# A change to a kernel

A Trainium2 kernel in raw Bass. Each change is traced through the code before it is run; then its result is given, and at the end why.

## The inputs

From the reference program:

~~~python
D_MODEL = 1024
BATCH = 1
SEQ = 256
DEPTH = 1
CHUNK = 64
D_MIX = D_MODEL
GM_GROUPS = 8
GM_GROUP_DIM = 64
GM_WIDTH = GM_GROUPS * GM_GROUP_DIM
GM_BLOCK = 128
DN_HEADS = 4
DN_HEAD_DIM = 128
DN_WIDTH = DN_HEADS * DN_HEAD_DIM
DN_CONV = 4
D_IN = 2 * GM_WIDTH + 4 * DN_WIDTH + 2 * DN_HEADS
D_FF = 2816
EPS = 1e-6
DEPTH_2 = 2
HEAD_DIM = 64
FOX_HEADS = 8
FOX_WIDTH = FOX_HEADS * HEAD_DIM
POOL_GROUPS = 4
POOL_WINDOWS = (2, 4, 8, 16)
POOL_WIDTH = D_MODEL - FOX_WIDTH
POOL_GROUP_DIM = POOL_WIDTH // POOL_GROUPS
Q_BLOCK = 128
IN_COLS = 4 * FOX_WIDTH + FOX_HEADS + POOL_WIDTH
SPLITS = (FOX_WIDTH, 2 * FOX_WIDTH, 3 * FOX_WIDTH, 4 * FOX_WIDTH, 4 * FOX_WIDTH + FOX_HEADS)
RWKV_HEADS = D_MODEL // HEAD_DIM
DECAY_LORA = 64
AAA_LORA = 64
MV_LORA = 32
GATE_LORA = 160
D_FF_2 = -(-(8 * D_MODEL) // (3 * 256)) * 256
RMS_EPS = 1e-6
GN_EPS = 64e-5
N_EVEN = (DEPTH_2 + 1) // 2
N_ODD = DEPTH_2 // 2
_drawn_inputs = setup_inputs
def setup_inputs(seed=0):
    out = dict(first_inputs(seed))
    for name, value in second_inputs(seed + 1).items():
        if name != "x":
            out[name + "_2"] = value
    return out
def setup_inputs(seed=0):
    import zlib
    import numpy as np
    out = dict(_drawn_inputs(seed))
    spreads = {}
    factors = {'gm_ln_b': 6.432,
     'hy_q_gain_2': 4.054,
     'hy_k_gain_2': 4.273,
     'rw_k_k_2': 6.054,
     'rw_ln_b_2': 6.831}
    for name, (base, spread) in spreads.items():
        noise = np.random.default_rng([zlib.crc32(name.encode()), seed]).standard_normal(out[name].shape)
        drawn = base * np.exp(spread * noise) if base else spread * noise
        out[name] = __import__('jax').numpy.asarray(drawn.astype(out[name].dtype))
    for name, factor in factors.items():
        out[name] = (out[name] * factor).astype(out[name].dtype)
    return out
~~~

## The kernel

This version passes the check below. Parts that the changes do not touch are left out, as marked.

~~~python
import itertools
from contextlib import ExitStack
import numpy as np
import concourse.bass as bass
from concourse import mybir
P = 128
TOK = 256
TT = TOK // P
D = 1024
KT = D // P
FF = 2816
GROUPS = FF // 256
CHUNK_COLS = 2048
RAW = 3
SPLIT = 3
# ... lines 16 to 46 left out
STAGES = [("ffn", 0), ("mix1", 0), ("ffn", 1), ("rms", 0), ("fox", 0), ("ffn", 2), ("rwkv", 0), ("ffn", 3)]
# ... lines 48 to 54 left out
def lay_out_chunk(name, a):
    kind, f, j = name
    ffn = {0: ("ffn1_w_gate", "ffn1_w_up", "ffn1_w_down", 0), 1: ("ffn2_w_gate", "ffn2_w_up", "ffn2_w_down", 0),
           2: ("ffn_w_gate_2", "ffn_w_up_2", "ffn_w_down_2", 0), 3: ("ffn_w_gate_2", "ffn_w_up_2", "ffn_w_down_2", 1)}
    if kind in ("gate", "up", "down"):
# ... lines 60 to 65 left out
    if kind == "lora":
# ... lines 67 to 69 left out
        if j == 1:
            tail = g1[:, P:].reshape(KT, P, 32).transpose(1, 0, 2).reshape(P, 256)
            top = np.concatenate([a["rw_w2_2"][0], a["rw_a2_2"][0]], 0)
# ... lines 73 to 106 left out
    cols, at = [], {}
    n = 0
    for name, m in parts.items():
        at[name] = n
# ... lines 111 to 149 left out
def build(nc, stream, consts, vectors, x_in, rows, kept_x, out):
    names = stream_plan(STAGES)
    CH = {name: c for c, name in enumerate(names)}
    NCH = len(names)
    PLAIN = {c for name, c in CH.items()
# ... lines 155 to 157 left out
    USE = {c: place for place, c in enumerate(use_order)}
    SLOT = {c: c % SPLIT for c in range(NCH)}
# ... lines 160 to 162 left out
        SLOT[CH[name]] = (CH[("w_out", 0, 3)] + free) % SPLIT
    LOWS = list(itertools.accumulate(int(c not in PLAIN) for c in range(NCH)))
    ctx = ExitStack()
    with ctx:
        def sb(name, shape, dt=F32):
            return ctx.enter_context(nc.sbuf_tensor(name, shape, dt))
        def sem(name):
            return ctx.enter_context(nc.semaphore(name))
        raw = sb("raw", [P, RAW, CHUNK_COLS])
        whi = sb("whi", [P, SPLIT, CHUNK_COLS], F32R)
        wlo = sb("wlo", [P, SPLIT, CHUNK_COLS], F32R)
# ... lines 174 to 182 left out
        with ExitStack() as below:
            f_both = below.enter_context(nc.sbuf_tensor("f_both", [P, 2, KT, TOK], F32R))
            f_hi, f_lo = f_both[:, 0, :, :], f_both[:, 1, :, :]
            below.enter_context(nc.sbuf_tensor("between", [P, H_AT - 2 * KT * TOK], F32))
            hhi = below.enter_context(nc.sbuf_tensor("hhi", [P, KT, TOK], F32R))
            hlo = below.enter_context(nc.sbuf_tensor("hlo", [P, KT, TOK], F32R))
        arena = sb("arena", [P, ARENA])
        psum = ctx.enter_context(nc.psum_tensor("psum", [P, 8, 512], F32))
# ... lines 191 to 210 left out
        S = {}
        def s(name):
            if name not in S:
                S[name] = sem(name)
            return S[name]
# ... lines 216 to 220 left out
        x_ready = S["x_ready"]
        high_made, low_made, chunk_used = S["high_made"], S["low_made"], S["chunk_used"]
# ... lines 223 to 234 left out
        def high(eng, c, i=None):
            loaded, slot = 16 * (c // RAW + 1), SLOT[c]
            used = max((USE[b] + 1 for b in range(c) if SLOT[b] == slot and b not in PLAIN), default=0)
            eng.wait_ge(raw_loaded[c % RAW], loaded if i is None else loaded + 32 * i)
            if used > 0:
                eng.wait_ge(chunk_used, used if i is None else used + 6 * i)
            if names[c] == FOX_NARROW:
                nc.scalar.activation(eight_columns(whi[:, slot, :]), eight_columns(raw[:, c % RAW, :]), ACT.Copy).then_inc(high_made, 1)
            else:
                nc.scalar.activation(whi[:, slot, :], raw[:, c % RAW, :], ACT.Copy).then_inc(high_made, 1)
        x_base = {}
# ... lines 246 to 250 left out
        class Highs:
            def __init__(self, eng):
                self.eng, self.next = eng, 0
            def upto(self, c):
                while self.next <= min(c, NCH - 1):
                    if self.next not in PLAIN:
                        high(self.eng, self.next)
                    self.next += 1
        def three_passes(out, w_hi, w_lo, h_hi, h_lo, weights_stand, start, stop, skip=False):
            if weights_stand:
                nc.tensor.matmul(out, w_hi, h_hi, start=start, stop=False, skip_group_check=skip)
                nc.tensor.matmul(out, w_hi, h_lo, start=False, stop=False, skip_group_check=skip)
                return nc.tensor.matmul(out, w_lo, h_hi, start=False, stop=stop, skip_group_check=skip)
            nc.tensor.matmul(out, h_hi, w_hi, start=start, stop=False, skip_group_check=skip)
            nc.tensor.matmul(out, h_hi, w_lo, start=False, stop=False, skip_group_check=skip)
            return nc.tensor.matmul(out, h_lo, w_hi, start=False, stop=stop, skip_group_check=skip)
# ... lines 267 to 275 left out
        def ffn_columns(slot, banks, wait=None):
            for j in range(2):
                for k in range(KT):
                    if wait and j == 0:
                        wait(k)
                    mm = ffn_tile(slot, banks[j], k, j)
            return mm
        def columns_out(slot, bank, hi=hhi, lo=hlo, halves=(0, 1), wait=None):
            for j in halves:
                for k in range(KT):
                    if wait and j == 0:
                        wait(k)
# ... lines 288 to 294 left out
        def tokens_out(slot, bank, hi=hhi, lo=hlo, n=256, halves=(0, 1), order=range(KT), wait=None, between=None):
            for m in halves:
                for k in order:
                    if wait and m == 0:
                        wait(k)
                    if between:
                        between(m, k)
                    w = (slice(None), slot, slice(k * 256, k * 256 + n))
                    t = (slice(None), k, slice(m * P, m * P + P))
                    mm = three_passes(psum[:, bank, m * 256:m * 256 + n], whi[w], wlo[w], hi[t], lo[t],
                                      False, k == order[0], k == order[-1])
            return mm
# ... lines 307 to 321 left out
        for st_, n_ in norm_of.items():
# ... lines 323 to 336 left out
        def mean_squares(eng, n, stage):
# ... lines 338 to 340 left out
            for i, part in enumerate(pieces(stage)):
                eng.wait_ge(x_ready, 4 * (stage - 1) + i + 1)
# ... lines 343 to 358 left out
        def halves_scalar(eng, n, stage, gain, h=hhi, amid=None):
            base = 4 * (stage - 1)
            def square(i, ready, to):
                m, half = HALVES[i]
                cols = slice(half * 512, half * 512 + 512)
                eng.wait_ge(x_ready, ready + i + 1)
# ... lines 365 to 375 left out
            first = base - 4 if rms else base
# ... lines 377 to 406 left out
        def halves_vector(eng, n, stage, gain, R):
# ... lines 408 to 424 left out
            else:
# ... lines 426 to 429 left out
                for m, half in HALVES:
                    xs = x[:, m, half * 512:half * 512 + 512]
                    nc.vector.scalar_tensor_tensor(out=xs, in0=xs, scalar=stat[:, 12 + m:13 + m],
                                                   in1=fin[:, half * 512:half * 512 + 512], op0=ALU.mult, op1=ALU.mult)\
                        .then_inc(x_ready, 1)
# ... lines 435 to 445 left out
        def scale_row(eng, n, R, bank):
            eng.wait_ge(s("r_spread"), spread_at[n])
            nc.vector.tensor_copy(R, psum[:, bank, 0:TOK]).then_inc(S["rms_scale"], 1)
# ... lines 449 to 452 left out
        def turn_half(eng, n, ready, i):
            m, half = HALVES[i]
            eng.wait_ge(x_ready, ready + i + 1)
# ... lines 456 to 459 left out
        def first_plain_tiles(eng, name, n, h, tiles, spread=None):
# ... lines 461 to 481 left out
        def right_half(eng, c, g, which, i=None, f=0):
            more = lambda v, k: v if i is None else v + k * i
            eng.wait_ge(chunk_used, more(c + 1, 6))
# ... lines 485 to 487 left out
        def pieces_scalar(eng, n, stage, highs):
            gain = VEC_AT[NORMS[n]]
            def square(j):
                if stage:
                    eng.wait_ge(x_ready, 4 * (stage - 1) + j + 1)
# ... lines 493 to 516 left out
            else:
                eng.wait_ge(S["x_loaded"], 16)
                for c in range(2):
                    for j in range(4):
# ... lines 521 to 527 left out
                        nc.scalar.activation(whi[:, c, cols], raw[:, c, cols], ACT.Copy).then_inc(s("first_high"), 1)
# ... lines 529 to 539 left out
        def pieces_vector(eng, n, stage, factor):
# ... lines 541 to 547 left out
            def first_low(c, j):
# ... lines 549 to 552 left out
                if j == 3:
                    eng.wait_ge(s("first_low"), 4 * c + 4)
                    nc.vector.tensor_copy(stat[:, 58:59], stat[:, 62:63]).then_inc(low_made, 1)
# ... lines 556 to 565 left out
            else:
                for j in range(4):
                    first_low(1, j)
                eng.wait_ge(chunk_used, CH[("gate", 0, 0)] + 1)
# ... lines 570 to 590 left out
        def turn_piece(eng, n, stage, j):
            if stage:
                eng.wait_ge(x_ready, 4 * (stage - 1) + j + 1)
            else:
                eng.wait_ge(S["x_loaded"], 16)
            for k in (2 * j, 2 * j + 1):
                for m in range(TT):
                    at = (k % 2) * 256 + m * P
                    mm = nc.tensor.transpose(psum[:, TURN_BANK[j], at:at + P], x[:, m, k * P:(k + 1) * P], const("ident"))
            mm.then_inc(S["turned"], 1)
# ... lines 601 to 607 left out
        def ffn_tensor(eng, f, n, stage):
# ... lines 609 to 611 left out
            def step(kind, c, g, start=False, stop=False, i=None):
                b, slot, more = g % 2, c % SPLIT, lambda v, k: v if i is None else v + k * i
                eng.wait_ge(low_made, more(LOWS[c], 6))
                if kind == "gate":
# ... lines 616 to 619 left out
                    ffn_columns(slot, GATE_BANKS).then_inc(chunk_used, 1)
                if kind == "up":
                    if g:
                        eng.wait_ge(product, GROUPS * f + more(g, 2))
                    ffn_columns(slot, UP_BANKS).then_inc(chunk_used, 1)
                if kind == "down":
# ... lines 626 to 637 left out
                    mm.then_inc(chunk_used, 1)
# ... lines 639 to 651 left out
            if stage:
                eng.wait_ge(low_made, LOWS[c0])
# ... lines 654 to 661 left out
            mm.then_inc(chunk_used, 1)
# ... lines 663 to 665 left out
            else:
                ffn_columns(1, UP_BANKS, wait=lambda k: eng.wait_ge(s("first_low"), 4 + k // 2 + 1)).then_inc(chunk_used, 1)
# ... lines 668 to 677 left out
        def ffn_scalar(eng, f, highs):
# ... lines 679 to 684 left out
            def act_highs(c, g, i=None):
                more = lambda v, k: v if i is None else v + k * i
                eng.wait_ge(product, GROUPS * f + more(g + 1, 2))
                if g >= 2:
                    eng.wait_ge(chunk_used, more(c, 6))
# ... lines 690 to 692 left out
            def group(c, g, i=None):
                if i is None:
                    highs.upto(c + 3)
# ... lines 696 to 701 left out
                elif g < GROUPS - 1:
                    highs.upto(c + 4)
                right_half(eng, c + 1, g, 1, i, f)
                act_highs(c, g, i)
                if i is None:
                    highs.upto(c + 5)
                else:
                    high(eng, c + 5, i)
            highs.upto(c0 + 2)
# ... lines 711 to 713 left out
            highs.upto(c0 + 3)
            right_half(eng, c0 + 1, 0, 1, f=f)
            act_highs(c0, 0)
            highs.upto(c0 + 4)
# ... lines 718 to 725 left out
        def ffn_vector(eng, f, n, next_lows=None):
# ... lines 727 to 729 left out
            def group(c, g, i=None):
                more = lambda v, k: v if i is None else v + k * i
                b = g % 2
                if (f, g) != (0, 0):
                    eng.wait_ge(chunk_used, more(c + 1, 6))
# ... lines 735 to 740 left out
                eng.wait_ge(chunk_used, more(c + 2, 6))
# ... lines 742 to 760 left out
            for piece, (m, half) in enumerate(HALVES):
                if piece == 3:
                    eng.wait_ge(chunk_used, c0 + 33)
                else:
                    eng.wait_ge(s("ffn_out"), 3 * f + piece + 1)
                xs = x[:, m, half * 512:half * 512 + 512]
                nc.vector.scalar_tensor_tensor(out=xs, in0=psum[:, down_bank(f, m, half), :], scalar=stat[:, 6 + m:7 + m],
                                               in1=xs, op0=ALU.mult, op1=ALU.add).then_inc(x_ready, 1)
# ... lines 769 to 777 left out
        def bank2(b):
            return psum[:, b, :].rearrange("p (a n) -> p a n", a=2)
        bank_read = {6: s("bank_read6"), 7: s("bank_read7")}
        PROJ = {}
        for name_ in names:
            if name_[0] in ("w_in", "hy_w_in", "rw") and name_ != FOX_NARROW:
                PROJ[name_] = len(PROJ)
        def proj_bank(name):
            return 6 + PROJ[name] % 2
        def plain_loaded(eng, c):
            eng.wait_ge(raw_loaded[c % RAW], 16 * (c // RAW + 1))
        def plain_columns(slot, bank, h, wait=None, parts=range(4)):
            for part in parts:
                j = part // 2
                for k in range(4 * (part % 2), 4 * (part % 2) + 4):
                    if wait and j == 0:
                        wait(k)
                    mm = nc.tensor.matmul(psum[:, bank, j * 256:(j + 1) * 256], raw[:, slot, k * 256 + j * P:k * 256 + j * P + P],
                                          h[:, k, :], start=k == 0, stop=k == KT - 1)
            return mm
        def plain_tokens(slot, bank, h, wait=None, n=256, parts=range(4), between=None):
            for part in parts:
                m = part // 2
                for k in range(4 * (part % 2), 4 * (part % 2) + 4):
                    if wait and m == 0:
                        wait(k)
                    if between:
                        between(m, k)
                    mm = nc.tensor.matmul(psum[:, bank, m * 256:m * 256 + n], h[:, k, m * P:m * P + P],
                                          raw[:, slot, k * 256:k * 256 + n], start=k == 0, stop=k == KT - 1)
            return mm
        def project(eng, name, form, **kw):
            c, q = CH[name], PROJ[name]
            if c in PLAIN:
                plain_loaded(eng, c)
            else:
                eng.wait_ge(low_made, LOWS[c])
            if q >= 2:
                eng.wait_ge(bank_read[6 + q % 2], q // 2)
            form(c % RAW if c in PLAIN else c % SPLIT, 6 + q % 2, **kw).then_inc(chunk_used, 1)
        def quarter(eng, name, form, part, h):
            c, q = CH[name], PROJ[name]
            if part == 0:
                plain_loaded(eng, c)
                if q >= 2:
                    eng.wait_ge(bank_read[6 + q % 2], q // 2)
            mm = form(c % RAW, 6 + q % 2, h, parts=(part,))
            if part == 3:
                mm.then_inc(chunk_used, 1)
        def projected(eng, name):
            eng.wait_ge(chunk_used, USE[CH[name]] + 1)
# ... lines 829 to 862 stand in the diff
        cin = area(MORE_AT + 2048, 2, 260)
        Dm, LTm, ATm = (area(512 * k, 8, 64) for k in range(3))
        TTm = area(2048, 8, 64)
        Tb, TTb, Xb, LTb, LTb_now = (area(at, 8, 32) for at in (1536, 1792, 2560, 2816, 5680))
        ngB = area(5168, 8, 64)
        sq = area(3120, 8, 256)
        qkv = area(7216, 12, 256)
        ktok = area(10288, 2, 512)
        vtok = area(11312, 2, 512)
# ... lines 872 to 914 left out
        def mix1_scalar(eng, highs, st):
            n, stage = norm_of[st], STAGES.index(st)
# ... lines 917 to 932 left out
            def silu(order, j):
# ... lines 934 to 936 left out
                else:
                    eng.wait_ge(bank_read[proj_bank(W_IN(j))], PROJ[W_IN(j)] // 2 + 1)
                nc.scalar.activation(qkv[:, t:t + 2, :], qkv[:, t:t + 2, :], ACT.Silu).then_inc(s("m1_silu"), 1)
                if t < 8:
                    eng.wait_ge(S["m1_silu"], order + 1)
# ... lines 942 to 957 left out
            nc.scalar.activation(hhi[:, :, :], hs, ACT.Copy).then_inc(s("m1_sp_high"), 1)
            highs.upto(CH[W_IN(9)])
# ... lines 960 to 963 left out
            highs.upto(CH[W_IN(2)])
            silu(4, 8)
            highs.upto(CH[W_IN(3)])
# ... lines 967 to 969 left out
            def gelu(j, to):
                projected(eng, W_IN(j))
                read(nc.scalar.activation(to, bank2(proj_bank(W_IN(j))), ACT.Gelu_apprx_tanh), W_IN(j))
# ... lines 973 to 980 left out
            def gate(j):
                projected(eng, W_IN(j))
                at, made = (j - 10) * 256, bank2(proj_bank(W_IN(j)))
# ... lines 984 to 987 left out
            highs.upto(CH[("w_out", 0, 0)])
            gelu(2, va[:, :, 0:256])
            highs.upto(CH[W_IN(10)])
            from_state(1)
            gelu(3, va[:, :, 256:512])
            highs.upto(CH[("w_out", 0, 1)])
            from_state(2)
            gate(10)
            highs.upto(CH[("w_out", 0, 2)])
# ... lines 997 to 1007 left out
            def high_a(j):
                eng.wait_ge(s("m1_gated"), j + 1)
                nc.scalar.activation(hhi[:, 2 * j:2 * j + 2, :], yraw[:, 2 * j:2 * j + 2, :], ACT.Copy).then_inc(s("m1_yhi"), 1)
            high_a(0)
            for b in range(2):
                eng.wait_ge(s("m1_oturned"), b + 1)
                nc.scalar.activation(hhi[:, 4 + 2 * b:6 + 2 * b, :], bank2(1 + b), ACT.Copy).then_inc(s("m1_yhi"), 1)
            gelu(1, yraw[:, 2:4, :])
            high_a(1)
        def mix1_vector(eng, st):
# ... lines 1018 to 1041 left out
            def first_conv():
                eng.wait_ge(bank_read[6], 1)
# ... lines 1044 to 1084 left out
            eng.wait_ge(bank_read[proj_bank(W_IN(12))], 1)
# ... lines 1086 to 1134 left out
            nc.vector.tensor_tensor(hlo[:, :, :], hs, hhi[:, :, :].bitcast(F32), ALU.subtract).then_inc(s("m1_pads_low"), 1)
# ... lines 1136 to 1194 left out
            for j in (2, 3):
                eng.wait_ge(bank_read[proj_bank(W_IN(j))], PROJ[W_IN(j)] // 2 + 1)
# ... lines 1197 to 1213 left out
            def gate_gains():
                for j in (10, 11):
                    eng.wait_ge(bank_read[proj_bank(W_IN(j))], PROJ[W_IN(j)] // 2 + 1)
# ... lines 1217 to 1234 left out
            def gated(j):
                name = W_IN(j)
                eng.wait_ge(bank_read[proj_bank(name)], PROJ[name] // 2 + 1)
# ... lines 1238 to 1240 left out
            def low_a(j):
                eng.wait_ge(s("m1_yhi"), 3 * j + 1)
                k = slice(2 * j, 2 * j + 2)
                nc.vector.tensor_tensor(hlo[:, k, :], yraw[:, k, :], hhi[:, k, :].bitcast(F32), ALU.subtract).then_inc(s("m1_ylo"), 1)
            gated(0)
            low_a(0)
            for b in range(2):
                eng.wait_ge(S["m1_yhi"], b + 2)
                nc.vector.tensor_tensor(hlo[:, 4 + 2 * b:6 + 2 * b, :], bank2(1 + b), hhi[:, 4 + 2 * b:6 + 2 * b, :].bitcast(F32),
                                        ALU.subtract).then_inc(s("m1_ylo"), 1)
            gated(1)
            low_a(1)
        def mix1_tensor(eng, st):
# ... lines 1254 to 1266 left out
            first_plain_tiles(eng, W_IN(6), n, h_first, range(4, KT), spread=5).then_inc(chunk_used, 1)
            gate_rows(range(4, KT)).then_inc(chunk_used, 1)
# ... lines 1269 to 1274 left out
            first_scaled = lambda slot, bank, h, parts: plain_columns(slot, bank, h, lambda k: eng.wait_ge(S["h_low"], 8 * n + k + 1), parts)
# ... lines 1276 to 1284 left out
            def split_quarter(j, part, of_tokens):
                name = W_IN(j)
                c, q = CH[name], PROJ[name]
                if part == 0:
                    eng.wait_ge(s("m1_pads_low"), 2)
                    eng.wait_ge(low_made, LOWS[c])
                    eng.wait_ge(bank_read[6 + q % 2], q // 2)
                mm = quarter_out(SLOT[c], 6 + q % 2, part, of_tokens)
                if part == 3:
                    mm.then_inc(chunk_used, 1)
# ... lines 1295 to 1315 left out
                nc.tensor.matmul(psum[r, 0, :], const("upto")[r, r], ngB[r, :, :], start=True, stop=False, skip_group_check=True)
# ... lines 1317 to 1486 left out
            columns(1, 1)
            columns(1, 2)
            eng.wait_ge(s("m1_on"), 1)
            for b in range(2):
                for k in range(2):
                    for m in range(2):
                        order = const("ident", 192)[:, 64:192] if k else const("ident")
                        mm = nc.tensor.transpose(psum[:, 1 + b, k * 256 + m * P:k * 256 + m * P + P],
# ... lines 1495 to 1502 stand in the diff
                for g in range(2):
                    eng.wait_ge(s("m1_xsum"), 2 * n_ + g - 1)
                    nc.gpsimd.tensor_tensor(LTb_now[:, 4 * g:4 * g + 4, :], LTb[:, 4 * g:4 * g + 4, :],
                                            four(const(f"block{LEVELS[n_]}", 32)), ALU.mult).then_inc(s("m1_level_masked"), 1)
        fqk = area(0, 8, 256)
        fsq = area(2048, 4, 512)
        qn = area(4096, 4, 512)
        lfB = area(6144, 2, 8 * P)
# ... lines 1511 to 1530 left out
        def fox_scalar(eng, highs, st):
            n, stage = norm_of[st], STAGES.index(st)
# ... lines 1533 to 1536 left out
            def square(j):
                projected(eng, N(j))
                nc.scalar.activation(fsq[:, j, :], psum[:, proj_bank(N(j)), :], ACT.Square).then_inc(s("m2_sq"), 1)
            def amid_halves(i):
                if i == 2:
                    square(0)
                else:
                    highs.upto(CH[N(i + 1)])
# ... lines 1545 to 1556 left out
            def values(j):
                projected(eng, N(j))
                for m in range(2):
                    ins = nc.scalar.activation(fv[:, m, (j - 4) * 256:(j - 4) * 256 + 256], bank2(proj_bank(N(j)))[:, m, :],
# ... lines 1561 to 1586 left out
            highs.upto(CH[N(3)])
            square(1)
            root(1)
            highs.upto(CH[N(9)])
# ... lines 1591 to 1593 left out
            highs.upto(CH[N(4)])
            square(3)
            root(3)
            for b in range(2):
                eng.wait_ge(s("m2_turned"), b + 1)
                nc.scalar.activation(fqk[:, 2 * b:2 * b + 2, :], bank2(b), ACT.Copy,
                                     scale=vec[:, VEC_AT["q_gain"]:VEC_AT["q_gain"] + 1]).then_inc(s("m2_unit"), 1)
            highs.upto(CH[N(5)])
            highs.upto(CH[N(10)])
            values(4)
            highs.upto(CH[N(6)])
# ... lines 1605 to 1608 left out
            highs.upto(CH[N(7)])
# ... lines 1610 to 1612 left out
            highs.upto(CH[N(7)] + 1)
# ... lines 1614 to 1617 left out
            highs.upto(CH[N(7)] + 2)
            exps(5)
            copy_turned(5)
            for j in (6, 7):
                projected(eng, N(j))
                for m in range(2):
                    ins = nc.scalar.activation(fog[:, m, (j - 6) * 256:(j - 6) * 256 + 256], bank2(proj_bank(N(j)))[:, m, :],
                                               ACT.Sigmoid, scale=stat[:, 4 + m:5 + m])
                read(ins, N(j))
            eng.wait_ge(chunk_used, CH[N(7)] + 1)
            for b in range(2):
                eng.wait_ge(s("m2_pooled"), b + 1)
                for g in (2 * b, 2 * b + 1):
                    nc.scalar.activation(hhi[:, 4 + g, :], bank2(b)[:, g % 2, :], ACT.Copy,
                                         scale=vec[:, VEC_AT["pool_scale"] + g:VEC_AT["pool_scale"] + g + 1])\
                        .then_inc(s("m2_yhi"), 1)
            for b in range(2):
                eng.wait_ge(s("m2_oturned"), b + 1)
                nc.scalar.activation(hhi[:, 2 * b:2 * b + 2, :], bank2(2 + b), ACT.Copy).then_inc(s("m2_yhi"), 1)
        def fox_vector(eng, st):
            halves_vector(eng, norm_of[st], STAGES.index(st), VEC_AT["fox_gain"], R_fox)
# ... lines 1639 to 1642 left out
            def scaled_pool(j):
                projected(eng, N(j))
# ... lines 1645 to 1671 left out
            for b in range(2):
                eng.wait_ge(s("m2_turned"), b + 4)
                nc.vector.tensor_copy(fqk[:, 4 + 2 * b:6 + 2 * b, :], bank2(2 + b)).then_inc(s("m2_keys"), 1)
# ... lines 1675 to 1677 left out
            def pool_sums():
                for j in (9, 10):
                    eng.wait_ge(bank_read[proj_bank(N(j))], PROJ[N(j)] // 2 + 1)
# ... lines 1681 to 1694 left out
            def logits(u):
# ... lines 1696 to 1698 left out
                if u >= 2:
                    eng.wait_ge(s("m2_p"), sum(len(x_[1]) for x_ in UNITS[:u - 1]))
# ... lines 1701 to 1723 left out
            for m in range(2):
                for j in (6, 7):
                    eng.wait_ge(bank_read[proj_bank(N(j))], PROJ[N(j)] // 2 + 1)
# ... lines 1727 to 1738 left out
        def fox_tensor(eng, st):
# ... lines 1740 to 1747 left out
            eng.wait_ge(low_made, LOWS[c])
            for k in range(KT):
                if k == 4:
                    turn_half(eng, n, 4 * (STAGES.index(st) - 2), 3)
                    eng.wait_ge(low_made, LOWS[CH[N(8)]])
# ... lines 1753 to 1757 left out
            mm.then_inc(chunk_used, 1)
            forget(range(4, KT)).then_inc(chunk_used, 1)
# ... lines 1760 to 1767 left out
            def quarter_of(j, part):
                name = N(j)
                c, q = CH[name], PROJ[name]
                if part == 0:
                    eng.wait_ge(low_made, LOWS[c])
                    eng.wait_ge(bank_read[proj_bank(name)], q // 2)
                mm = quarter_out(c % SPLIT, proj_bank(name), part, j in (5, 6, 7))
                if part == 3:
                    mm.then_inc(chunk_used, 1)
# ... lines 1777 to 1780 left out
            eng.wait_ge(bank_read[proj_bank(N(0))], PROJ[N(0)] // 2 + 1)
            eng.wait_ge(bank_read[proj_bank(N(1))], PROJ[N(1)] // 2 + 1)
# ... lines 1783 to 1790 left out
            eng.wait_ge(bank_read[proj_bank(N(2))], PROJ[N(2)] // 2 + 1)
            eng.wait_ge(bank_read[proj_bank(N(3))], PROJ[N(3)] // 2 + 1)
# ... lines 1793 to 1822 left out
            def turn_p(u):
                eng.wait_ge(s("m2_p"), sum(len(x_[1]) for x_ in UNITS[:u + 1]))
# ... lines 1825 to 1880 left out
            out_tensor(eng, "hy_w_out", s("m2_ylo"), {4: 1, 5: 2, 6: 3, 7: 4, 0: 5, 1: 5, 2: 6, 3: 6},
                       norm_of[st] + 1, STAGES.index(st) + 1)
# ... lines 1883 to 1933 left out
        def variant_used(eng, v):
            if 1 <= v < 4:
                eng.wait_ge(s("rw_first"), v)
            else:
                eng.wait_ge(chunk_used, USE[CH[RW(FIRST_OF[v] + 3)]] + 1)
        def counted(eng, name, k, chunk):
            if k < 4:
                eng.wait_ge(s(name), 2 * k)
            else:
                eng.wait_ge(s(name), 7)
                eng.wait_ge(chunk_used, chunk + 1)
        head_rows = lambda h: slice(64 * h, 64 * h + 64)
        sum_bank = lambda c, h: 6 + (h + c) % 2
        def rwkv_scalar(eng, highs, st):
# ... lines 1948 to 1956 left out
            def root(b):
                eng.wait_ge(s("rw_sums"), b + 1)
                nc.scalar.activation(roots[:, 2 * b:2 * b + 2, :], bank2(b), ACT.Sqrt).then_inc(s("rw_root"), 1)
            for j in range(4):
                name = RW(4 + j)
                projected(eng, name)
                read(nc.scalar.activation(kx[:, 2 * j:2 * j + 2, :], bank2(proj_bank(name)), ACT.Copy), name)
# ... lines 1964 to 1978 left out
            for k in range(8):
# ... lines 1980 to 1982 left out
                nc.scalar.activation(sw[:, k, :], bank2(2 + b)[:, k % 2, :], ACT.Sigmoid, bias=V_AT("w0", k)).then_inc(s("rw_sig"), 1)
                nc.scalar.activation(aa[:, k, :], bank2(4 + b)[:, k % 2, :], ACT.Sigmoid, bias=V_AT("a0", k)).then_inc(s("rw_sig"), 1)
            for j in range(4):
                name = RW(j)
                highs.upto(CH[name] + 2)
                projected(eng, name)
                eng.wait_ge(s("rw_kx"), 4)
                read(nc.scalar.activation(rr[:, 2 * j:2 * j + 2, :], bank2(proj_bank(name)), ACT.Copy), name)
# ... lines 1991 to 1998 left out
            def copy_values(j):
                name = RW(8 + j)
                highs.upto(CH[name] + 2)
                projected(eng, name)
                read(nc.scalar.activation(vt[:, :, j * 256:(j + 1) * 256], bank2(proj_bank(name)), ACT.Copy), name)
# ... lines 2004 to 2049 left out
            def gate(b):
                if b < 3:
                    eng.wait_ge(s("rw_late_sum"), LATE_SUMS[("g", b)])
                else:
                    eng.wait_ge(chunk_used, USE[L2] + 1)
                nc.scalar.activation(gate_copy[:, 2 * b:2 * b + 2, :], bank2(GATE_BANK[b]), ACT.Copy).then_inc(s("rw_gate"), 1)
            def y_high(b):
                eng.wait_ge(s("rw_gated"), (4, 6, 7, 8)[b])
                nc.scalar.activation(hhi[:, 2 * b:2 * b + 2, :], yt[:, 2 * b:2 * b + 2, :], ACT.Copy).then_inc(s("rw_yhi"), 1)
# ... lines 2059 to 2085 left out
            copy_r(3)
            late_squares(2)
            copy_u(3)
            deviation(0)
            deviation(1)
            gate(1)
            late_squares(3)
            copy_y(3)
            deviation(2)
# ... lines 2095 to 2100 stand in the diff
            for b in range(1, 4):
                y_high(b)
        def rwkv_vector(eng, st):
            n = norm_of[st]
            steps = Steps(eng, "dve_step")
            scaled_rows(eng, n)
            nc.vector.memset(lw[:, 2, :], 0.0)
            steps(nc.vector.memset(ht[:, :, 0:1], 0.0))
            def mix_tile(v, k):
# ... lines 2110 to 2132 left out
            for j in range(4):
                name = RW(4 + j)
                eng.wait_ge(bank_read[proj_bank(name)], PROJ[name] // 2 + 1)
# ... lines 2136 to 2162 left out
            for j in range(0, 4):
                eng.wait_ge(bank_read[proj_bank(RW(j))], PROJ[RW(j)] // 2 + 1)
# ... lines 2165 to 2178 left out
            def value_sums(j):
                eng.wait_ge(bank_read[proj_bank(RW(8 + j))], PROJ[RW(8 + j)] // 2 + 1)
                steps(nc.vector.tensor_reduce(heads_of(vsum, j), values_of(j), AX_X, ALU.add))
            def centre_values(j):
                for m in range(TT):
# ... lines 2184 to 2304 left out
            def y_low(b):
                k = slice(2 * b, 2 * b + 2)
                eng.wait_ge(s("rw_yhi"), b + 1)
                nc.vector.tensor_tensor(hlo[:, k, :], yt[:, k, :], hhi[:, k, :].bitcast(F32), ALU.subtract)\
                    .then_inc(s("rw_ylo"), 1)
# ... lines 2310 to 2331 left out
        def rwkv_tensor(eng, st):
# ... lines 2333 to 2336 left out
            def first(v, bank, half, c, at, width, stride):
# ... lines 2338 to 2362 left out
            first(1, 0, 0, L0, 0, P, 256).then_inc(s("rw_first"), 1)
            square_sums(3)
            first(2, 0, 1, L0, 0, P, 256).then_inc(s("rw_first"), 1)
            eng.wait_ge(s("rw_root"), 2)
            first(3, 1, 0, L0, P, P, 256).then_inc(chunk_used, 1)
            first(3, 1, 1, L1, D, 32, 32).then_inc(s("rw_first"), 1)
# ... lines 2369 to 2386 left out
            second(3).then_inc(chunk_used, 1)
# ... lines 2388 to 2398 left out
            for j in range(3):
                project(eng, RW(8 + j), plain_tokens, h=variant_x[1], wait=made(5) if j == 0 else None,
# ... lines 2401 to 2602 left out
            def gates(b):
                for k in range(2):
                    o = bank2(GATE_BANK[b])[:, k, :]
                    at = (2 * b + k) * P
                    w = (slice(None), L2 % SPLIT, slice(at, at + P))
                    three_passes(o, whi[w], wlo[w], gm_hi, gm_lo, True, True, False)
                    w = (slice(None), L2 % SPLIT, slice(D + at, D + at + P))
                    mm = three_passes(o, whi[w], wlo[w], gt_hi, gt_lo, True, False, True)
                mm.then_inc(s("rw_late_sum") if b < 3 else chunk_used, 1)
            def turned(src, b, bank):
                for k in range(2):
                    for m in range(2):
                        mm = nc.tensor.transpose(psum[:, bank, k * 256 + m * P:k * 256 + m * P + P],
# ... lines 2616 to 2619 left out
            eng.wait_ge(low_made, LOWS[L2])
# ... lines 2621 to 2645 left out
            eng.wait_ge(s("rw_gated"), 2)
            turned(bv, 3, BONUS_BANK[3])
            eng.wait_ge(s("rw_ub"), 8)
            eng.wait_ge(s("rw_yn"), 7)
            turned(Y, 0, TURNED[0])
            turned(Y, 1, TURNED[1])
            eng.wait_ge(s("rw_gate"), 3)
            eng.wait_ge(s("rw_yn"), 8)
            turned(Y, 2, TURNED[2])
# ... lines 2655 to 2680 stand in the diff
                over8 = const(f"half{LEVELS[n]}", 64).rearrange("p (a n) -> p a n", a=1).broadcast_to((P, 8, 64))
                for q in range(2):
                    eng.wait_ge(s("rw_masked"), 8 * m + 2 * q + 2)
                    eng.wait_ge(s("rw_xsum"), at_level(m, n, q) - 1)
                    nc.gpsimd.tensor_tensor(LT_level[q], LR[m][q][:, :, 0:64], over8, ALU.mult)\
                        .then_inc(s("rw_level_masked"), 1)
            def to_tokens(m, i_):
                pcb = pc[:, :, 2 * m:2 * m + 2].rearrange("p k (c a) -> p k c a", a=1).broadcast_to((P, 8, 2, 64))
# ... lines 2689 to 2708 left out
        def _(sp):
# ... lines 2710 to 2717 left out
            def load(c):
                if c - RAW in PLAIN:
                    sp.wait_ge(chunk_used, USE[c - RAW] + 1)
                else:
                    sp.wait_ge(low_made, LOWS[c - RAW])
                sp.dma_start(raw[:, c % RAW, :], stream[c]).then_inc(raw_loaded[c % RAW], 16)
            def load_ffn(c0):
# ... lines 2725 to 2727 left out
                with sp.Fori(0, GROUPS - 1) as i:
                    for r in range(3):
                        sp.wait_ge(low_made, LOWS[c0 + r] + 3 * i)
# ... lines 2731 to 2734 left out
            for st in STAGES:
# ... lines 2736 to 2740 left out
                    c += 1
            for piece, (m, half) in enumerate(HALVES):
                sp.wait_ge(x_ready, 4 * (len(STAGES) - 1) + piece + 1)
                cols = slice(half * 512, half * 512 + 512)
                sp.dma_start(out[m * P:m * P + P, cols], x[:, m, cols]).then_inc(S["stored"], 16)
            sp.wait_ge(S["stored"], 64)
        @block.gpsimd
        def _(pool):
# ... lines 2749 to 2754 stand in the diff
            def lows_ffn(c0):
                for c in range(c0, c0 + 3):
                    if c >= 2:
                        low(c)
                with pool.Fori(0, GROUPS - 1) as i:
                    for r in range(3):
                        low(c0 + 3 + r, i)
            pool.wait_ge(low_made, 2)
            c = 0
            for st in STAGES:
# ... lines 2765 to 2767 left out
                while c < NCH and names[c][0] not in ("gate", "up", "down"):
# ... lines 2769 to 2772 left out
                    if c not in PLAIN:
                        low(c)
                    c += 1
                    if c == CH[("rw_o", 0, 1)]:
                        rwkv_pool(pool)
        @block.scalar
        def _(act_eng):
# ... lines 2780 to 2782 left out
            for k, st in enumerate(STAGES):
# ... lines 2784 to 2793 left out
        def _(dve):
# ... lines 2795 to 2806 left out
            for k, st in enumerate(STAGES):
# ... lines 2808 to 2813 left out
                if st[0] == "ffn":
                    pieces_vector(dve, norm_of[st], k, 0.5 if st[1] < 2 else 1.0)
                    ffn_vector(dve, st[1], norm_of[st],
                               (lambda tiles: first_lows(dve, norm_of[st] + 1, VEC_AT["fox_gain"], tiles)) if st[1] == 1 else None)
        @block.tensor
        def _(pe):
            for k, st in enumerate(STAGES):
# ... lines 2821 to 2828 left out
def kernel(**inputs):
    import concourse.bacc as bacc
    from concourse.bass_utils import run_bass_kernel_spmd
    a = {k: np.asarray(v) for k, v in inputs.items()}
    names = stream_plan(STAGES)
# ... lines 2834 to 2838 left out
    rows = {k: np.ascontiguousarray(v) for k, v in rows.items()}
    arrays = {"stream": stream, "consts": CONSTS, "vectors": lay_out_vectors(a), "x_in": a["x"].reshape(TOK, D), **rows}
    nc = bacc.Bacc("TRN2", target_bir_lowering=False, num_devices=1, dynamic_dma_scratch_size=1024)
    h = {k: nc.dram_tensor(k, v.shape, mybir.dt.from_np(v.dtype), kind="ExternalInput").ap() for k, v in arrays.items()}
    out = nc.dram_tensor("out", (TOK, D), F32, kind="ExternalOutput").ap()
    build(nc, h["stream"], h["consts"], h["vectors"], h["x_in"], {k: h[k] for k in rows},
          nc.dram_tensor("kept_x", (P, TT * D), F32, kind="Internal").ap(), out)
    r = run_bass_kernel_spmd(nc, [arrays], core_ids=[0])
    return r.results[0]["out"].reshape(1, TOK, D)
~~~

## The check

Each version is built for the chip and then run in the instruction-level simulator with its race detector on. The run must end, and the outputs must be finite and agree with the reference within bounds. A version can fail by a data race, a semaphore race, a deadlock, NaN or inf, wrong values, a read of memory that it has not written, or a refusal by the build. The simulator fills memory that was never written with NaN and refuses most reads of bytes that still belong to an earlier tile.

## Change 1, to the kernel above

~~~diff
--- before.py
+++ after.py
@@ -829,34 +829,65 @@
         def read(ins, name):
             return ins.then_inc(bank_read[proj_bank(name)], 1)
         def add_out(eng, kind, j):
-            projected(eng, (kind, 0, j))
+            projected(eng, (kind, 0, max(j, 1)))
             xs = x[:, :, j * 256:(j + 1) * 256]
-            nc.vector.tensor_tensor(xs, xs, bank2(6 + j % 2), ALU.add).then_inc(x_ready, 1)
-        def tokens_out_late(slot, bank, order, late, wait):
-            for tiles in ([k for k in order if k not in late], late):
-                for m in range(TT):
-                    for k in tiles:
-                        if m == 0:
-                            wait(k)
-                        w, t = (slice(None), slot, slice(k * 256, k * 256 + 256)), (slice(None), k, slice(m * P, m * P + P))
-                        mm = three_passes(psum[:, bank, m * 256:m * 256 + 256], whi[w], wlo[w], hhi[t], hlo[t],
-                                          False, (k, m) == (order[0], 0), k == order[-1], skip=True)
+            if j < 2:
+                at = pair_place(kind, j)
+                nc.vector.tensor_tensor(xs[:, 0, :], xs[:, 0, :], psum[:, PAIR_BANKS[kind][0], at:at + 256], ALU.add)
+                nc.vector.tensor_tensor(xs[:, 1, :], xs[:, 1, :], psum[:, PAIR_BANKS[kind][1], at:at + 256], ALU.add).then_inc(x_ready, 1)
+            else:
+                nc.vector.tensor_tensor(xs, xs, bank2(LAST_BANKS[kind][j - 2]), ALU.add).then_inc(x_ready, 1)
+        PAIR_BANKS = {"w_out": (7, 3), "hy_w_out": (6, 7), "rw_o": (6, 7)}
+        LAST_BANKS = {"w_out": (6, 7), "hy_w_out": (0, 6), "rw_o": (0, 6)}
+        def pair_slots(kind):
+            return [SLOT[CH[(kind, 0, j)]] for j in range(2)]
+        def pair_place(kind, j):
+            slots = pair_slots(kind)
+            return 256 * int(slots[j] > slots[1 - j])
+        def pair_tiles(kind, tiles, first, m):
+            low, top = sorted(pair_slots(kind))
+            out = psum[:, PAIR_BANKS[kind][m], :].rearrange("p (a n) -> p a n", a=2)
+            for k in tiles:
+                w = (slice(None), slice(low, top + 1, top - low), slice(k * 256, k * 256 + 256))
+                t = (slice(None), k, slice(m * P, m * P + P))
+                three_passes(out, whi[w], wlo[w], hhi[t], hlo[t], False, k == first, False, skip=True)
+        def single_tiles(kind, j, tiles):
+            at, slot = pair_place(kind, j), pair_slots(kind)[j]
+            for m in range(TT):
+                for k in tiles:
+                    w, t = (slice(None), slot, slice(k * 256, k * 256 + 256)), (slice(None), k, slice(m * P, m * P + P))
+                    mm = three_passes(psum[:, PAIR_BANKS[kind][m], at:at + 256], whi[w], wlo[w], hhi[t], hlo[t], False,
+                                      False, k == tiles[-1], skip=True)
             return mm
-        def out_tensor(eng, kind, ready, order, n, stage, late=()):
-            for j in range(4):
-                c = CH[(kind, 0, j)]
-                eng.wait_ge(low_made, LOWS[c])
-                if j < 2:
-                    eng.wait_ge(bank_read[6 + j], sum(1 for n_, q_ in PROJ.items() if USE[CH[n_]] < USE[c] and q_ % 2 == j))
-                else:
-                    eng.wait_ge(x_ready, x_base[kind] + j - 1)
-                wait = (lambda k: eng.wait_ge(ready, order[k])) if j == 0 else None
-                if j == 0 and late:
-                    tokens_out_late(SLOT[c], 6, list(order), late, wait).then_inc(chunk_used, 1)
-                else:
-                    tokens_out(SLOT[c], 6 + j % 2, order=list(order), wait=wait).then_inc(chunk_used, 1)
-                if j:
-                    turn_piece(eng, n, stage, j - 1)
+        def last_out(eng, kind, n, stage, order=range(KT)):
+            c = [CH[(kind, 0, j)] for j in range(4)]
+            eng.wait_ge(low_made, LOWS[c[2]])
+            tokens_out(SLOT[c[2]], LAST_BANKS[kind][0], order=order).then_inc(chunk_used, 1)
+            turn_piece(eng, n, stage, 0)
+            turn_piece(eng, n, stage, 1)
+            eng.wait_ge(low_made, LOWS[c[3]])
+            tokens_out(SLOT[c[3]], LAST_BANKS[kind][1], order=order).then_inc(chunk_used, 1)
+            turn_piece(eng, n, stage, 2)
+        def out_tensor(eng, kind, ready, order, n, stage):
+            c = CH[(kind, 0, 0)]
+            tiles = list(order)
+            banks_read = lambda b: sum(1 for n_, q_ in PROJ.items() if USE[CH[n_]] < USE[c] and q_ % 2 == b - 6)
+            eng.wait_ge(low_made, LOWS[CH[(kind, 0, 1)]])
+            for b in PAIR_BANKS[kind]:
+                if b >= 6:
+                    eng.wait_ge(bank_read[b], banks_read(b))
+            for m in range(TT):
+                for k in tiles[:-2]:
+                    if m == 0:
+                        eng.wait_ge(ready, order[k])
+                    pair_tiles(kind, (k,), tiles[0], m)
+            for k in tiles[-2:]:
+                eng.wait_ge(ready, order[k])
+            for j in range(2):
+                single_tiles(kind, j, tiles[-2:]).then_inc(chunk_used, 1)
+            if LAST_BANKS[kind][0] >= 6:
+                eng.wait_ge(bank_read[LAST_BANKS[kind][0]], banks_read(LAST_BANKS[kind][0]))
+            last_out(eng, kind, n, stage, tiles)
         h_first = area(H_AT, KT, TOK)
         QUARTERS = [slice(32 * i_, 32 * i_ + 32) for i_ in range(4)]
         hs = area(MORE_AT, KT, TOK)
@@ -1495,8 +1526,7 @@
                                                  Om[:, m, (2 * b + k) * P:(2 * b + k) * P + P], order)
                 mm.then_inc(s("m1_oturned"), 1)
             columns(1, 3)
-            out_tensor(eng, "w_out", s("m1_ylo"), {0: 1, 1: 1, 4: 2, 5: 2, 6: 3, 7: 3, 2: 4, 3: 4}, n + 1, STAGES.index(st) + 1,
-                       late=(2, 3))
+            out_tensor(eng, "w_out", s("m1_ylo"), {0: 1, 1: 1, 4: 2, 5: 2, 6: 3, 7: 3, 2: 4, 3: 4}, n + 1, STAGES.index(st) + 1)
         def mix1_pool(eng, levels):
             eng.wait_ge(s("m1_tturned"), 2)
             for n_ in levels:
@@ -2095,6 +2125,7 @@
             gate(2)
             deviation(3)
             gate(3)
+            highs.upto(CH[("rw_o", 0, 2)])
             y_high(0)
             eng.wait_ge(s("rw_out"), 8)
             eng.dma_start(x[:, :, :].rearrange("p m d -> p (m d)"), kept_x).then_inc(s("x_back"), 16)
@@ -2655,26 +2686,16 @@
             eng.wait_ge(s("rw_gated"), 3)
             turned(Y, 3, TURNED[3])
             idle_constants(3, 7)
-            outs = [CH[("rw_o", 0, j)] for j in range(4)]
             for j in range(2):
-                eng.wait_ge(low_made, LOWS[outs[j]])
-            for b in range(4):
+                eng.wait_ge(low_made, LOWS[CH[("rw_o", 0, j)]])
+            for b in range(3):
                 eng.wait_ge(s("rw_ylo"), b + 1)
-                for j in range(2):
-                    for m in range(TT):
-                        for k in (2 * b, 2 * b + 1):
-                            w, t = (slice(None), SLOT[outs[j]], slice(k * 256, k * 256 + 256)), (slice(None), k, slice(m * P, m * P + P))
-                            mm = three_passes(psum[:, 6 + j, m * 256:m * 256 + 256], whi[w], wlo[w], hhi[t], hlo[t], False,
-                                              (k, m) == (0, 0), k == KT - 1, skip=True)
-                    if b == 3:
-                        mm.then_inc(chunk_used, 1)
-            stage = STAGES.index(st) + 1
-            turn_piece(eng, n + 1, stage, 0)
-            for j in (2, 3):
-                eng.wait_ge(low_made, LOWS[outs[j]])
-                eng.wait_ge(x_ready, x_base["rw_o"] + j - 1)
-                tokens_out(SLOT[outs[j]], 6 + j % 2).then_inc(chunk_used, 1)
-                turn_piece(eng, n + 1, stage, j - 1)
+                for m in range(TT):
+                    pair_tiles("rw_o", (2 * b, 2 * b + 1), 0, m)
+            eng.wait_ge(s("rw_ylo"), 4)
+            for j in range(2):
+                single_tiles("rw_o", j, (6, 7)).then_inc(chunk_used, 1)
+            last_out(eng, "rw_o", n + 1, STAGES.index(st) + 1)
         def rwkv_pool(eng):
             eng.wait_ge(s("rw_scaled"), 1)
             def level_mask(m, n):
@@ -2749,6 +2770,8 @@
             def low(c, i=None):
                 slot = SLOT[c]
                 pool.wait_ge(high_made, LOWS[c] - 2 if i is None else LOWS[c] - 2 + 3 * i)
+                if names[c] == ("rw_o", 0, 2):
+                    pool.wait_ge(s("rw_ylo"), 4)
                 part = eight_columns if names[c] == FOX_NARROW else lambda chunk: chunk
                 nc.gpsimd.tensor_tensor(part(wlo[:, slot, :]), part(raw[:, c % RAW, :]), part(whi[:, slot, :]).bitcast(F32), ALU.subtract)\
                     .then_inc(low_made, 1)
~~~

### Trace

**Step 1. Hunks in order.**
- `add_out`: waits for chunk `max(j, 1)`. Pieces 0 and 1 read two PSUM banks in two instructions; pieces 2 and 3 read `LAST_BANKS`.
- `tokens_out_late` is removed. `PAIR_BANKS`, `LAST_BANKS`, `pair_slots`, `pair_place`, `pair_tiles`, `single_tiles` and `last_out` are new. `out_tensor` is rewritten; it touches banks 0, 3, 6, 7, `chunk_used`, `bank_read`, `low_made`, `x_ready`.
- mix1: the call loses `late=(2, 3)`.
- `rwkv_scalar`: adds `highs.upto(CH[("rw_o", 0, 2)])` before `y_high(0)`.
- `rwkv_tensor`: uses pair tiles, single tiles, then `last_out`.
- pool `low`: for `("rw_o", 0, 2)` it also waits `rw_ylo` at 4.

**Step 2. Is the paired matmul legal, and do columns match slots?** `three_passes(..., False, ...)` makes `hhi[t]` stationary, [128,128], and `whi[w]` moving, [128,2,256]: 512 columns. The output is `psum[:, bank, :]` viewed as (2,256), 512 fp32, exactly one 2 KiB bank, which is the limit in the Trainium skill's PSUM page. Slots for consecutive c are e.g. (1,2): `slice(1,3,1)`; or (2,0): low 0, top 2, `slice(0,3,2)`, giving 0 and 2. The element step is 2048 or 4096, within 16 bits. In the second case `pair_place` for j=0 is `256*int(2>0)`=256 and for j=1 it is 0, matching the low slot first. Equal slots would give step 0; the remap line `SLOT[CH[name]] = ...` has its name list left out, but distinct slots are already needed for both chunks to stand together. Columns agree.

**Step 3. Does accumulation hold?** For w_out the tiles are [0,1,4,5,6,7,2,3]. Pair tiles take 0,1,4,5,6,7; `start` only at k=0, once per bank (m=0 in bank 7, m=1 in bank 3). That first pass writes all 512 columns and sets their bits. The middle trip, k=5, has start False and adds. Single tiles 2 and 3 write 256 columns with start False, so they add, and no second start clears the other half. All eight k and three passes occur for each (j, m). For rw_o the pairs are 0..5 with first 0, and the singles (6,7). For hy the tiles are [4,5,6,7,0,1] then [2,3], first 4. Sums are complete, and `skip=True` covers the open group.

**Step 4. Are operands ready?** `out_tensor` waits `LOWS` of chunk 1, and lows are made in order, so chunk 0 is covered. In m=0 each k waits `order[k]`: 1,1,2,2,3,3; m=1 then needs none. The last two wait 4. hy waits 1,2,3,4,5,5 and then 6. rw_o waits `rw_ylo` 1,2,3 and then 4. Each tile is waited for before its first read.

**Step 5. Who reads the pair banks, and does PE write them early?** Two `chunk_used` increments come, one per `single_tiles`, with chunk 0 first, so `USE` still counts right. Could the add of piece 0 read while j=1 is still writing the same banks? It waits chunk 1's use, which is after j=1's last matmul; matmuls complete in order. PE then writes `LAST_BANKS[0]`: 6 for w_out (pair 7,3), 0 for the others (pair 6,7). These are different banks. The second last bank, 7 or 6, is a pair bank; before it PE issues `turn_piece(...,1)`, which waits `x_ready` for piece 1, after all four pair reads. That wait replaces the removed `x_base` waits.

**Step 6. The unsignalled first add.** For m=0 the tensor_tensor carries no increment; the m=1 one carries `x_ready`. VectorE's queue is strict FIFO by the Trainium skill's PSUM page, and the later instruction's completion carries the count. The halves of `xs` are disjoint, so there is no read-after-write between the two. Each has one PSUM input, which is legal.

**Step 7. Old readers of the banks.** Bank 7 for w_out waits `bank_read[7]`; bank 6 waits before `last_out`. Bank 3 has no `bank_read`. Its first write is m=1, k=0, after `m1_ylo` ≥ 3, which follows `m1_yhi`, `m1_oturned` and `m1_on`, so state work feeding `Om` is behind it. Bank 3's exact users are left out. Bank 0 in hy: scalar reads it as `bank2(0)` for `m2_yhi`, and the lows of tiles 4 and 5 follow; `m2_ylo` ≥ 6 passes before bank 0 is written. Bank 0 in rw_o: written after `rw_ylo` ≥ 4, which follows `y_high(3)` and `rw_gated` 8, so the gate and turned banks have been consumed.

**Step 8. `TURN_BANK` against 0 and 3.** If `TURN_BANK[0]` were 3, `turn_piece` 0 of w_out could meet the piece 1 add; if `TURN_BANK[0]` or `[1]` were 0, it would hit piece 2's sum. The table is left out, so this stays open and cannot carry a finding.

**Step 9. Can the new order of chunk 2 before `turn_piece` 0 hang?** Chunk 2's high must not wait on `turned`. w_out: `highs.upto(CH[("w_out", 0, 2)])` is already in `mix1_scalar`. rw_o: the added call supplies it. hy: `fox_scalar` stops at `CH[N(7)] + 2`, apparently hy chunk 1, so chunk 2 is made in the part of `pieces_scalar` left out. Its visible `square(0)` waits `x_ready` of piece 0, which now needs only chunks 0 and 1; that closes without chunk 2. A `turned` wait before that high would close a cycle, but no printed line shows one. Chunk 3's high needs chunk 0's slot, already released, and PE waits for chunk 3's low only after two turns.

**Step 10. The added rwkv high and pool wait.** `high` for rw_o 2 sits after `gate(3)`, which waits `USE[L2] + 1`. If L2 holds the slot, its use is already passed; any other earlier occupant is used before the output too, and not by rw_o itself, since slots of rw_o 0 and 1 differ by c mod 3. The raw load waits the low or use of c−3, before rw_o 0. So `y_high(0)` is not blocked by something that needs it. On Pool, rw_o 2's low follows `rwkv_pool` and rw_o 1's low; `rw_ylo` 4 comes from vector, which needs `rw_yhi` and no rw_o low. PE waits rw_o 2's low only after its singles, themselves after `rw_ylo` 4. No cycle.

**Step 11. Removed names.** `outs`, `stage` and `late` had their printed uses replaced. `PAIR_BANKS` is assigned after `add_out` is defined but before any call. `SLOT` and `CH` already exist.

**Step 12. Weighing.** No printed line yields a fault. The riskiest new access is the bank reuse in `last_out`, closed by `turn_piece(eng, n, stage, 1)` waiting for piece 1's add. Remaining doubt: `TURN_BANK` against 0 and 3, and where hy chunk 2's high is made in `pieces_scalar`. The forecast is a pass, with a hang at hy or a bank conflict as the alternatives.

Verdict before the run: it passes the check (chance of passing: 72 in 100).

### Result

The version passed the check.

## Why change 1 passed

A near version failed with a data race:

~~~text
PsumBankConflict: PSUM bank conflict (core 0): DVE READ(psum) and the earlier PE WRITE(psum) both use PSUM bank 7, partitions 0-31, and nothing orders them: the earlier instruction is PE instruction #1900 and engine DVE is only synchronized with PE instructions through #1894.
Prior Instruction I-5145 :  PE Matmult out=[dt.float32@psum_set+3840:[[4096, 128], [1, 256]]] in=[dt.float32r@whi_set+4864:[[6144, 128], [1, 256]], dt.float32r@hlo_set+768:[[2048, 128], [1, 128]]] start_tensor_calc=False stop_tensor_calc=True tile_size=(128, 128) tile_position=(0, 0) 
[cut]
~~~

From that version to this one:

~~~diff
--- before.py
+++ after.py
@@ -830,5 +830,5 @@
             return ins.then_inc(bank_read[proj_bank(name)], 1)
         def add_out(eng, kind, j):
-            projected(eng, (kind, 0, j))
+            projected(eng, (kind, 0, max(j, 1)))
             xs = x[:, :, j * 256:(j + 1) * 256]
             if j < 2:
~~~

It could most easily have broken in `add_out` for piece 0. For `w_out`, pieces 0 and 1 share PSUM banks 7 and 3, 256 columns each, and `single_tiles` finishes j=0 before j=1. A wait on chunk 0's use would let VectorE read its half while TensorE still writes the other half of the same bank. `projected(eng, (kind, 0, max(j, 1)))` makes piece 0 wait for chunk 1's use, raised by j=1's last matmul.

The near version waits on `(kind, 0, j)`. Its message names PE instruction #1900 writing `psum_set+3840`: bank 7 (7 × 512 = 3584), column 256. `whi_set+4864` is slot 2, tile 3, and `hlo_set+768` is tile 3, m=0, with stop set. Of the three paired outputs only `w_out` puts m=0 in bank 7, so this is the last m=0 matmul of one of its `single_tiles` calls. Column 256 marks the higher slot, which does not by itself say which j. DVE is synchronized through #1894, six instructions earlier; each m takes six matmuls (two tiles, three passes), so #1894 fits the end of j=0 and #1900 belongs to j=1. The message cuts the reader off, but `max(j, 1)` changes the wait of piece 0 alone, so the reader is piece 0's add, and in bank 7 that is the one for `xs[:, 0, :]`.

The deciding rule is in the message and the Trainium skill's PSUM page: two engines on one bank and quadrant must be ordered, disjoint columns included. The near version was not run on a chip.

The trace in hindsight. Step 5 decided it: it asked whether piece 0's add could read "while j=1 is still writing the same banks" and closed that with chunk 1's use, the line the near version lacks. Step 12 instead ranks the reuse in `last_out` as riskiest; the near run shows the pair wait matters too.

Steps 2 and 7 to 10 leaned on left-out lines: older users of banks 0 and 3, `TURN_BANK`, where the `hy_w_out` chunk 2 high is made ("apparently hy chunk 1"), and the `SLOT` remap. The pass shows no conflict or hang from them in the simulator, though not which hidden lines ensure it. Step 6 draws completion from a FIFO queue, more than the skill states; the simulator accepted that ordering.

To carry over. When two outputs that had a PSUM bank each are packed into one on the same quadrants, and TensorE does not wait for the first half's reader before it writes the other half, make every reader of either half wait for the last matmul writing any column of that bank on those quadrants, not for its own half's completion count.
